# A change to a kernel

A Trainium2 kernel in raw Bass. Each change is traced through the code before it is run; then its result is given, and at the end why.

## The inputs

From the reference program:

~~~python
D_MODEL = 1024
BATCH = 1
SEQ = 512
DEPTH = 2
GLA_HEADS = 4
GLA_DK = 64
GLA_DV = 128
GLA_RANK = 16
GLA_TAU = 16.0
GLA_CHUNK = 64
DIFF_HEADS = 4
DIFF_DH = 64
DIFF_DV = 2 * DIFF_DH
Q_BLOCK = 128
REL_BUCKETS = 32
REL_MAX_DIST = 128
N_GROUPS = 4
EXPERTS_PER_GROUP = 8
N_EXPERTS = N_GROUPS * EXPERTS_PER_GROUP
TOP_K = 2
D_EXPERT = D_MODEL // 2
RMS_EPS = 1e-6
GLA_QK_W = GLA_HEADS * GLA_DK
GLA_V_W = GLA_HEADS * GLA_DV
DIFF_QK_W = DIFF_HEADS * 2 * DIFF_DH
DIFF_V_W = DIFF_HEADS * DIFF_DV
IN_SPLITS = (GLA_QK_W, GLA_QK_W, GLA_V_W, GLA_V_W, GLA_RANK, GLA_RANK,
             DIFF_QK_W, DIFF_QK_W, DIFF_V_W, D_MODEL, D_MODEL)
D_IN = GLA_QK_W * 2 + GLA_V_W * 2 + GLA_RANK * 2 + DIFF_QK_W * 2 + DIFF_V_W + D_MODEL * 2
HEAD_DIM = 64
D_MIX = D_MODEL
N_Q_HEADS = 8
N_KV_HEADS = 2
GQA_GROUP = N_Q_HEADS // N_KV_HEADS
ATTN_W = N_Q_HEADS * HEAD_DIM
KV_W = N_KV_HEADS * HEAD_DIM
N_SG_HEADS = 4
SG_W = N_SG_HEADS * HEAD_DIM
SG_CHUNK = 128
N_CONV_GROUPS = 4
def setup_inputs(seed=0):
    out = dict(first_inputs(seed))
    for name, value in second_inputs(seed + 1).items():
        if name != "x":
            out[name + "_2"] = value
    return out
def setup_inputs(seed=0):
    import zlib
    import numpy as np
    out = dict(_drawn_inputs(seed))
    spreads = {}
    factors = {'gla_b_up': 4.742,
     'gla_norm_g': 3.679,
     'diff_qnorm_g': 7.592,
     'diff_knorm_g': 8.0,
     'diff_lambda': 5.028,
     'diff_subnorm_g': 3.385,
     'b_router_group': 8.0,
     'b_router_expert': 5.876,
     'norm1_g_2': 3.873,
     'q_norm_g_2': 8.0,
     'k_norm_g_2': 8.0,
     'sg_norm_g_2': 8.0,
     'norm2_g_2': 5.01}
    for name, (base, spread) in spreads.items():
        noise = np.random.default_rng([zlib.crc32(name.encode()), seed]).standard_normal(out[name].shape)
        drawn = base * np.exp(spread * noise) if base else spread * noise
        out[name] = __import__('jax').numpy.asarray(drawn.astype(out[name].dtype))
    for name, factor in factors.items():
        out[name] = (out[name] * factor).astype(out[name].dtype)
    return out
~~~

## The kernel

This version passes the check below. Parts that the changes do not touch are left out, as marked.

~~~python
import math
from contextlib import ExitStack
import numpy as np
import concourse.bass as bass
from concourse import mybir
ALU = mybir.AluOpType
ACT = mybir.ActivationFunctionType
F32R = mybir.dt.float32r
F32 = mybir.dt.float32
I32 = mybir.dt.int32
AX_X = mybir.AxisListType.X
P = 128
D = 1024
KD = D // P
SEQ = 512
NT = SEQ // P
DEPTH = 2
EPS = 1e-6
CH = 64
NCH = SEQ // CH
GQK, GV, RANK = 256, 512, 16
BUCKETS, HEADS = 32, 4
NEXP, NGRP, EPG = 32, 4, 8
# ... lines 24 to 31 left out
NOWHERE = 4096.0
# ... lines 33 to 39 stand in the diff
BLOCKS = NEXP + EXTRA
# ... lines 41 to 59 left out
    def __init__(self, sem, per, credit=0):
        self.sem, self.per, self.credit, self.given = sem, per, credit, 0
    def more(self, k=1):
        self.given += k
        return k
    def at(self, step, n):
        return step * self.per + (self.credit + n)
# ... lines 67 to 69 left out
        self.order, self.done, self.freed = order, done, freed
        count, last, self.nth, self.banks, self.priors = {}, {}, {}, {}, {}
# ... lines 72 to 83 left out
    def by(self, name):
        return self.freed[self.order[self.index[name]][1]]
    def freed_at(self, step, name):
        return self.by(name).at(step, self.nth[name])
# ... lines 88 to 111 left out
    for tile, sums in KEYS_VALUES:
        t += [(tile, "A")] + [(name, "A") for name in sums]
# ... lines 114 to 155 left out
PAIRS = 4 * NT
# ... lines 157 to 159 left out
def filled(j):
    return [FILL[j][0]] if j in FILL and FILL[j][2] == 3 else []
def values_of(j):
    return (j - 6) // 4 if j >= 6 and j % 4 == 2 else None
# ... lines 164 to 183 stand in the diff
    for i in range(KF):
        t += [(("ug", i), "V", (2 * i + 2) % 8), (("uv", i), "V", (2 * i + 3) % 8)]
    t += [(("dn", m), "V", (2 * KF + 2 + m) % 8) for m in range(KD)]
# ... lines 187 to 204 left out
        self.at = {b[0]: n for n, b in enumerate(blocks)}
# ... lines 206 to 211 left out
        before = [last for _, last, s, _ in self.blocks[:n] if s == self.slot(name)]
# ... lines 213 to 222 left out
def program(nc, ctx, inp, out):
# ... lines 224 to 227 left out
    psum = ctx.enter_context(nc.psum_tensor("psum", [P, 8, 512], F32))
    xT = sb("xT", [P, KD, SEQ])
    at = nc.sbuf_base
    hT = sb("hT", [P, KD, SEQ])
    h_low = nc.alloc_sbuf_tensor_at("s_h_low", [P, KD, SEQ], F32R, offset=at)
    at = nc.sbuf_base
# ... lines 234 to 237 left out
    at = nc.sbuf_base
# ... lines 239 to 241 left out
    at = nc.sbuf_base
    T = sb("temps", [P, 4, 512])
    rank_high = nc.alloc_sbuf_tensor_at("s_rank_high", [P, 512], F32R, offset=at + 2048)
    at = nc.sbuf_base
    aT = sb("aT", [P, 2, NT, P])
    aT_high = nc.alloc_sbuf_tensor_at("s_aT_high", [P, 2, 512], F32R, offset=at)
    ident = sb("ident", [P, P])
# ... lines 249 to 252 left out
    at = nc.sbuf_base
    keep = sb("keep", [P, SEQ])
    keep_high = nc.alloc_sbuf_tensor_at("s_keep_high", [P, 512], F32R, offset=at)
    at = nc.sbuf_base
# ... lines 257 to 260 left out
    par = sb("par", [P, 160])
    mod = sb("mod", [P, 48])
    at = nc.sbuf_base
# ... lines 264 to 328 left out
    bq, bk, bv = U[:, 0:4], U[:, 4:6], U[:, 6].rearrange("p (t c) -> p t c", t=NT)
    su, sv = U[:, 7:9], U[:, 9:11].rearrange("p a (t c) -> p (a t) c", c=256)
    cb, cc = U[:, 11:13], U[:, 13:15]
    cos_t, sin_t, sv_raw = U[:, 15], U[:, 16], U[:, 15:17]
    bp = U[:, 17:21]
# ... lines 334 to 341 left out
    few = lamv
    squares_1 = [U[:, 22 + k, :] for k in range(4)] + [T[:, k, :] for k in range(4)]
# ... lines 344 to 354 stand in the diff
    hid_hi = [units_high[:, k, :] for k in range(6)] + [aT_high[:, 0, :], aT_high[:, 1, :], keep_high[:, :], wup_high[:, :], cact_high[:, :]]
    hid_hi += [hid_low[:, k, :] for k in range(KF - EARLY)]
    hid_lo = [h_low[:, k, :] for k in range(KD)] + [slot_rows_low[:, k, :] for k in range(KD)] + [hid_low[:, 16 + k, :] for k in range(6)]
    up_rows = [hid_low[:, k, :] for k in range(KD)], [hid_low[:, KD + k, :] for k in range(KD)]
    PA = {"b_ada": 0, "n1": 48, "n2": 56, "bup": 64, "gn": 68, "sub": 69, "qn": 70, "kn": 71}
    NPA = 72
    PB = {"f0": 0, "f1": 44, "f2": 88, "n1": 132, "n2": 140, "qn": 148, "kn": 149, "cw": 150}
# ... lines 362 to 365 left out
    def sig(name, per, credit=0):
        return Signal(sem(name), per, credit)
    TA = Tickets(ta, sig("a_tickets_done", len(ta)),
                 {"V": sig("a_freed_by_vector", counts(ta, "V"), 2 * NT - 1), "A": sig("a_freed_by_scalar", counts(ta, "A"))})
    TB = Tickets(tb, sig("b_tickets_done", len(tb), len(tb)),
                 {"V": sig("b_freed_by_vector", counts(tb, "V"), KD), "A": sig("b_freed_by_scalar", counts(tb, "A"))})
# ... lines 372 to 424 left out
    m_scattered = [sem(f"m_scattered{u}") for u in range(2)]
# ... lines 426 to 432 stand in the diff
    inverse_made = sig("b_inverse_roots", 3)
    squares_added = sig("b_squares_added", 2)
    h_low_b = sig("b_h_low", 2 * KD)
    head_squared_b = sig("b_head_squared", 5)
    query_made = sig("b_query_made", 4)
    sv_squared = sig("b_sv_squared", NT)
    sv_mean = sig("b_sv_mean", 1)
    sv_normed = sig("b_sv_normed", NT)
    max_negated_b = sig("b_negated_max", PAIRS)
    sums_inverted = sig("b_sums_inverted", 4)
    gated, convolved = sig("b_gated", 2), sig("b_convolved", 2)
# ... lines 444 to 462 left out
    def tok(t, n=1):
        return slice(t * P, (t + n) * P)
# ... lines 465 to 671 left out
                    pool.wait_ge(TA.by(("L", NT * (h - 1) - 1, 1)).sem, TA.freed_at(l, ("L", NT * (h - 1) - 1, 1)))
# ... lines 673 to 676 left out
            pool.wait_ge(TA.done.sem, TA.done_at(l, ("L", HEADS * NT - 1, 1)))
# ... lines 678 to 729 left out
            pool.wait_ge(TB.freed["V"].sem, TB.freed["V"].at(l, 0))
# ... lines 731 to 742 left out
                    pool.wait_ge(TB.done.sem, TB.done_at(l, ("par", 1)))
# ... lines 744 to 746 left out
    def _(pe):
# ... lines 748 to 777 left out
            pe.wait_ge(TA.freed["V"].sem, l * TA.freed["V"].per + 1)
            def opened(name):
                prior = TA.prior(name)
                if prior:
                    pe.wait_ge(TA.by(prior).sem, TA.freed_at(l, prior))
                else:
                    pe.wait_ge(TA.freed["V"].sem, l * TA.freed["V"].per + max(TA.bank(name), 1))
                return psum[:, TA.bank(name), :]
            def done(last):
                last.then_inc(TA.done.sem, TA.done.more())
# ... lines 788 to 792 left out
            def block_parts(name):
                n = SPLIT_A.index(name)
                pe.wait_ge(weights_high_a.sem, weights_high_a.at(l, n + 1))
                pe.wait_ge(weights_low_a.sem, weights_low_a.at(l, n + 1))
                return slot_parts(4 + n % 2), slot_parts(RA.slot(name))
# ... lines 798 to 995 left out
                        pe.wait_ge(TA.by(("T", j)).sem, TA.freed_at(l, ("T", j)))
# ... lines 997 to 1140 left out
        with pe.Fori(0, DEPTH) as l:
            pe.wait_ge(TB.freed["V"].sem, TB.freed["V"].at(l, 0))
            def opened(name):
                prior = TB.prior(name)
                if prior:
                    pe.wait_ge(TB.by(prior).sem, TB.freed_at(l, prior))
                return psum[:, TB.bank(name), :]
            def done(last):
                last.then_inc(TB.done.sem, TB.done.more())
            def block_parts(name):
                n = SPLIT_B.index(name)
                pe.wait_ge(weights_high.sem, weights_high.at(l, n + 1))
                k = KF if name[0] == "dn" else KD
                return (*(parts[:, s, 0:size_b(name)].rearrange("p (k n) -> p k n", k=k) for s in (4 + n % 2, RB.slot(name))), n)
# ... lines 1155 to 1163 left out
            h_rows = tuple([x[:, k, :] for k in range(KD)] for x in h_parts)
# ... lines 1165 to 1169 left out
            def first_tiles(names, w, cols, norm, rows=h_rows, between=(None, None)):
                outs = [opened(name) for name in names]
                for k in range(KD):
                    pe.wait_ge(h_high_b.sem, h_high_b.at(l, KD * norm + k + 1))
                    for o, c0 in zip(outs, cols):
                        mm(o, w[0][:, k, c0:c0 + P], rows[0][k], k == 0, False)
                if between[0]:
                    between[0]()
                for o, c0 in zip(outs, cols):
                    term(o, w, c0, rows, 1, TERMS)
                if between[1]:
                    between[1]()
                pe.wait_ge(h_low_b.sem, h_low_b.at(l, KD * (norm + 1)))
                for o, c0 in zip(outs, cols):
                    done(term(o, w, c0, rows, 2, TERMS))
            def token_sums(name, added, norm):
                o = opened(name)
                pe.wait_ge(squares_added.sem, squares_added.at(l, norm + 1))
                for t in range(NT):
                    last = mm(o[:, t:t + 1], added[:, tok(t)], ones[:, 0:1], True, True)
                done(last)
# ... lines 1191 to 1203 left out
            def rope_swap(x):
                o = opened(("sw", x))
                if x == 0:
                    pe.wait_ge(rope_in.sem, rope_in.at(l, 3 * 16))
                raw = ("kk",) if x == 0 else ("q", x - 1)
                pe.wait_ge(TB.by(raw).sem, TB.freed_at(l, raw))
                done(mm(o, swap, T[:, 3, :] if x == 0 else bq[:, x - 1, :], True, True))
            pe.wait_ge(params_in_b.sem, params_in_b.at(l, 10 * 16))
# ... lines 1212 to 1222 stand in the diff
            o = opened(("vt",))
            pe.wait_ge(TB.by(("v",)).sem, TB.freed_at(l, ("v",)))
            for t in range(NT):
                last = pe.transpose(o[:, tok(t)], v_raw[:, tok(t)], ident[:])
            done(last)
            w = block_parts(("in", 0))
# ... lines 1229 to 1244 left out
            def weighted_values(i):
                o = opened(("pv", i))
                settle(pe)
                for c in range(2):
                    last_turned = ("T", NT * i + NT - 1, c)
                    pe.wait_ge(TB.by(last_turned).sem, TB.freed_at(l, last_turned))
                if i == 0:
                    pe.wait_ge(TB.by(("vt",)).sem, TB.freed_at(l, ("vt",)))
                for k in range(NT):
                    for c in range(2):
                        last = mm(o[64 * c:64 * c + 64, :], bv[:, k, 64 * (i // 2):64 * (i // 2) + 64], bwT[c][:, k, :], k == 0, k == NT - 1)
                done(last)
# ... lines 1257 to 1267 left out
            for j in range(PAIRS + 3):
                if j < PAIRS:
                    i, t = divmod(j, NT)
                    if t == 0:
                        pe.wait_ge(query_made.sem, query_made.at(l, i + 1))
                    if i % 2 == 0 and t == 0:
                        pe.wait_ge(TB.by(("k", i // 2)).sem, TB.freed_at(l, ("k", i // 2)))
                    banks = [opened(("L", j, c)) for c in range(2)]
# ... lines 1276 to 1281 stand in the diff
                    name, a, b = FILL[j]
                    w = block_parts(("in", 2 if name[0] in ("sv", "cb") else 3))
                    o = opened(name) if a == 0 else psum[:, TB.bank(name), :]
                    for n in range(a, b):
                        last = term(o, w, (256 if name[0] in ("cx", "cb") else 0) + P * name[1], h_rows, n)
                    if b == 3:
                        done(last)
                if j == PAIRS + 2:
                    w = block_parts(("wo", 0))
                    low_of_block(w)
                    outs = []
# ... lines 1293 to 1307 stand in the diff
                    if kind == "ws":
                        pe.wait_ge(tables_in.sem, tables_in.at(l, 6 * 16))
                        for h in range(4):
                            last = pe.transpose(o[:, tok(h)], wsr[:, h, :], ident[:])
                    elif kind == "svt":
                        x = BESIDE[j][1]
                        pe.wait_ge(TB.by(("sv", 1)).sem, TB.freed_at(l, ("sv", 1)))
# ... lines 1315 to 1362 left out
        pe.wait_ge(TB.freed["V"].sem, DEPTH * TB.freed["V"].per + KD)
# ... lines 1364 to 1368 left out
    def _(ve):
# ... lines 1370 to 1383 left out
        ve.memset(sc[:, 39:40], 0.0).then_inc(TA.freed["V"].sem, 2 * NT - 1)
        with ve.Fori(0, DEPTH) as l:
            linkA.given = 0
            def link(ins):
                ins.then_inc(linkA.sem, linkA.more())
                ve.wait_ge(linkA.sem, linkA.at(l, linkA.given))
            def done(name):
                ve.wait_ge(TA.done.sem, TA.done_at(l, name))
                return psum[:, TA.bank(name), :]
            def inverse_of_root(name):
                root = norm_roots[NORMS.index(name)]
                ve.wait_ge(TA.by(name).sem, TA.freed_at(l, name))
                link(ve.reciprocal(root, root))
                return root
# ... lines 1398 to 1401 left out
            def add_ada(j):
                o = done(("ada", j))[:, 0:P]
                if j in (0, 4):
                    ins = ve.tensor_copy(T[:, 0, 0:P], o)
                else:
                    ve.wait_ge(TA.by(("ada", j - 1)).sem, TA.freed_at(l, ("ada", j - 1)))
                    ins = ve.tensor_tensor(T[:, 0, 0:P], o, T[:, 0, 0:P], ALU.add)
# ... lines 1409 to 1417 left out
            ve.tensor_scalar(stat[:, 0:4], done(("n1",))[:, 0:4], 1.0 / D, EPS, ALU.mult, ALU.add).then_inc(TA.by(("n1",)).sem, TA.by(("n1",)).more())
# ... lines 1419 to 1422 left out
            ve.tensor_copy(par[:, 0:NPA], done(("par",))[:, 0:NPA]).then_inc(TA.by(("par",)).sem, TA.by(("par",)).more())
            ve.wait_ge(TA.by(("par",)).sem, TA.freed_at(l, ("par",)))
# ... lines 1425 to 1432 left out
                    ins.then_inc(TA.by(("nb",)).sem, TA.by(("nb",)).more())
# ... lines 1434 to 1544 left out
                        ve.wait_ge(TA.done.sem, TA.done_at(l, ("T", i - 2)))
# ... lines 1546 to 1551 left out
                                                                      ALU.add, ALU.max, sc[:, 8 + 2 * b + c:9 + 2 * b + c]).then_inc(TA.by(("L", i, c)).sem, TA.by(("L", i, c)).more())
                    ve.wait_ge(TA.by(("L", i, 1)).sem, TA.freed_at(l, ("L", i, 1)))
# ... lines 1554 to 1589 left out
            def add_square(k):
                ve.wait_ge(x_squared.sem, x_squared.at(l, NT + k + 1))
                ins = ve.tensor_tensor(U[:, 0, :], U[:, 0, :], U[:, k, :], ALU.add)
                if k < KD - 1:
                    link(ins)
                else:
                    ins.then_inc(squares_added_a.sem, squares_added_a.more())
# ... lines 1597 to 1605 left out
            ve.tensor_scalar(stat[:, 0:4], done(("n2",))[:, 0:4], 1.0 / D, EPS, ALU.mult, ALU.add).then_inc(TA.by(("n2",)).sem, TA.by(("n2",)).more())
# ... lines 1607 to 1766 left out
            for t in range(NT):
                if t < NT - 1:
                    add_rows(t + 1)
                for i in (2 * t, 2 * t + 1):
                    o = done(("yt", i))
                    for f in range(4):
                        k = 4 * (i % 2) + f
                        ins = ve.scalar_tensor_tensor(out=xT[:, k, tok(t)], in0=o[:, tok(f)], scalar=mod[:, 40 + k:41 + k], in1=xT[:, k, tok(t)], op0=ALU.mult, op1=ALU.add)
                    ins.then_inc(TA.by(("yt", i)).sem, TA.by(("yt", i)).more())
        ve.wait_ge(params_in.sem, (DEPTH + 1) * params_in.per)
        ve.wait_ge(TA.freed["V"].sem, DEPTH * TA.freed["V"].per + (2 * NT - 1))
        ve.memset(sc[:, 39:40], 0.0).then_inc(TB.freed["V"].sem, KD)
# ... lines 1779 to 1785 stand in the diff
                ins.then_inc(linkB.sem, linkB.more())
                ve.wait_ge(linkB.sem, linkB.at(l, linkB.given))
            def done(name):
                ve.wait_ge(TB.done.sem, TB.done_at(l, name))
                return psum[:, TB.bank(name), :]
            def inverse_of_root(which, sums):
# ... lines 1792 to 1813 stand in the diff
                ins = ve.tensor_tensor(squares[0], squares[0], squares[k], ALU.add)
                if k < KD - 1:
                    ins.then_inc(linkS, 1)
                    links[0] += 1
# ... lines 1818 to 1834 stand in the diff
                ve.wait_ge(TB.by(("sw", x)).sem, TB.freed_at(l, ("sw", x)))
                turned = ve.tensor_tensor(place, place, T[:, 2, :], ALU.add)
                if x == 0:
                    link(turned)
                else:
                    turned.then_inc(query_made.sem, query_made.more())
                    ve.wait_ge(query_made.sem, query_made.at(l, x))
                ve.wait_ge(root_taken_b.sem, root_taken_b.at(l, 2 + x))
                inverse = ve.reciprocal(few[:, 112 + 8 * x:120 + 8 * x], few[:, 72 + 8 * x:80 + 8 * x])
                if x == 0:
                    inverse.then_inc(inverse_made.sem, inverse_made.more())
# ... lines 1846 to 1852 stand in the diff
                ve.wait_ge(TB.by(("pv", i)).sem, TB.freed_at(l, ("pv", i)))
                ve.tensor_tensor(bq[:, i, :], bq[:, i, :], o, ALU.mult).then_inc(TB.by(("rb", i)).sem, TB.by(("rb", i)).more())
            for j in range(PAIRS + 3):
                if j < PAIRS:
                    i, t = divmod(j, NT)
                    b = 2 * (j % 2)
                    ve.wait_ge(TB.done.sem, TB.done_at(l, ("L", j, 1)))
                    link(ve.tensor_reduce(few[:, 152 + b:154 + b], psum[:, b:b + 2, :], AX_X, ALU.max))
                    r = 120 + 8 * i + 2 * t
                    ve.scalar_tensor_tensor(out=few[:, 156 + b:158 + b], in0=few[:, 152 + b:154 + b], scalar=-1.0, in1=few[:, r:r + 2],
                                            op0=ALU.mult, op1=ALU.mult).then_inc(max_negated_b.sem, max_negated_b.more())
                if j >= 4 and j % NT == 0:
                    i = j // NT - 1
# ... lines 1866 to 1885 stand in the diff
                    o = done(name)
                    ve.tensor_tensor(T[:, 2 + x, :].rearrange("p (t s) -> p t s", t=NT), o.rearrange("p (t s) -> p t s", t=NT),
                                     bsb[:, x:x + 1, :].to_broadcast([P, NT, P]), ALU.add).then_inc(TB.by(name).sem, TB.by(name).more())
                    ve.wait_ge(TB.by(name).sem, TB.freed_at(l, name))
                    ve.wait_ge(TB.by(("su", x)).sem, TB.freed_at(l, ("su", x)))
                    ve.tensor_tensor(su[:, x, :], T[:, 2 + x, :], su[:, x, :], ALU.mult).then_inc(gated.sem, gated.more())
                if j == PAIRS + 2:
# ... lines 1893 to 1899 stand in the diff
                    for t in range(NT):
                        ve.scalar_tensor_tensor(out=sv[:, t, :], in0=sv[:, t, :], scalar=few[:, 24 + t:25 + t], in1=gvb, op0=ALU.mult, op1=ALU.mult).then_inc(sv_normed.sem, sv_normed.more())
                if j in (4, 11):
# ... lines 1903 to 1908 stand in the diff
                if j == 15:
                    for x in range(2):
                        ve.wait_ge(TB.by(("cb", x)).sem, TB.freed_at(l, ("cb", x)))
                        ve.tensor_tensor(cb[:, x, :], T[:, x, :], cb[:, x, :], ALU.mult).then_inc(convolved.sem, convolved.more())
                for k in MIX_SPLIT.get(j, ()):
                    ve.wait_ge(mix_high.sem, mix_high.at(l, MIX_ORDER.index(k) + 1))
                    ve.tensor_tensor(h_low[:, k, :], mix[k], h_hi[:, k, :].bitcast(F32), ALU.subtract).then_inc(mix_low.sem, mix_low.more())
            for m in range(KD):
                ve.tensor_tensor(xT[:, m, :], done(("wo", m)), xT[:, m, :], ALU.add).then_inc(TB.by(("wo", m)).sem, TB.by(("wo", m)).more())
# ... lines 1918 to 1926 stand in the diff
            def low_hidden(k):
                ve.wait_ge(hidden_high.sem, hidden_high.at(l, k + 1))
                ve.tensor_tensor(hid_lo[k], hid[k], hid_hi[k].bitcast(F32), ALU.subtract).then_inc(hidden_low.sem, hidden_low.more())
# ... lines 1930 to 1944 left out
            for k in range(EARLY, KF):
# ... lines 1946 to 1955 stand in the diff
    @block.scalar
    def _(ae):
        def copy(o, i, scale=None):
            return ae.activation(o, i, ACT.Copy) if scale is None else ae.activation(o, i, ACT.Copy, scale=scale)
# ... lines 1960 to 1966 left out
        with ae.Fori(0, DEPTH) as l:
            settle(ae)
            before = ae.value_load(cells[0:1, 0:1], min_val=0, max_val=BLOCKS)
            def done(name):
                ae.wait_ge(TA.done.sem, TA.done_at(l, name))
                return psum[:, TA.bank(name), :]
            def squares(first, ready, rows=hT):
                for k in range(KD):
                    ready(k)
                    ae.activation(rows[:, k, :], xT[:, k, :], ACT.Square).then_inc(x_squared.sem, x_squared.more())
# ... lines 1977 to 1998 left out
                ae.wait_ge(TA.freed["V"].sem, l * TA.freed["V"].per + (2 * t + 1))
                ae.activation(hT[:, :, tok(t)], xT[:, :, tok(t)], ACT.Square).then_inc(x_squared.sem, x_squared.more())
            ae.wait_ge(TA.by(("n1",)).sem, TA.freed_at(l, ("n1",)))
# ... lines 2002 to 2008 left out
                    ae.wait_ge(TA.by(("nb",)).sem, TA.freed_at(l, ("nb",)))
# ... lines 2010 to 2088 left out
                    ae.wait_ge(TA.by(("L", 11, 1)).sem, TA.freed_at(l, ("L", 11, 1)))
# ... lines 2090 to 2097 left out
                        copy(wT[:, :, tok(j % NT)], o.rearrange("p (k s) -> p k s", k=NT)).then_inc(TA.by(("T", j)).sem, TA.by(("T", j)).more())
# ... lines 2099 to 2106 left out
                        ae.wait_ge(TA.by(("L", 15, 1)).sem, TA.freed_at(l, ("L", 15, 1)))
# ... lines 2108 to 2139 left out
            ae.wait_ge(TA.by(("n2",)).sem, TA.freed_at(l, ("n2",)))
# ... lines 2141 to 2151 left out
            def copy_x(number, u):
                ae.wait_ge(m_x_turned.sem, m_x_turned.at(number, u + 1))
                ae.wait_ge(m_in_read[1].sem, m_in_read[1].at(number, u - 1))
                for k in range(4):
                    for j in range(2):
                        slots, f = slice(P * k + CAP * j, P * k + CAP * j + CAP), 4 * j + k
                        ins = ae.activation(xsT[u % 2][:, k, CAP * j:CAP * j + CAP], psum[:, 2, slots], ACT.Identity,
# ... lines 2159 to 2185 left out
            for t in range(NT):
                for c in range(2):
                    rows = ys_rows[c * SEQ + t * P:c * SEQ + (t + 1) * P, :]
                    ae.dma_start(y01[t][c], rows).then_inc(y_loaded[t].sem, y_loaded[t].more(16))
        with ae.Fori(0, DEPTH) as l:
            def done(name):
                ae.wait_ge(TB.done.sem, TB.done_at(l, name))
                return psum[:, TB.bank(name), :]
# ... lines 2194 to 2203 stand in the diff
                last = {name: last for name, last, *_ in RB.blocks}[SPLIT_B[n - 2]]
                if n >= 2:
                    ae.wait_ge(TB.done.sem, TB.done_at(l, last))
# ... lines 2207 to 2219 stand in the diff
                name = ("kk",) if x == 0 else ("q", x - 1)
                o = done(name)
                if x >= 2:
                    ae.wait_ge(TB.done.sem, TB.done_at(l, ("ss", x - 2)))
                ae.activation(T[:, x % 2, :], o, ACT.Square).then_inc(head_squared_b.sem, head_squared_b.more())
                if x == 0:
                    take(name, T[:, 3, :], par[:, PB["kn"]:PB["kn"] + 1])
                else:
                    take(name, bq[:, x - 1, :], sc[:, 7:8])
# ... lines 2229 to 2244 stand in the diff
            head_root(1)
# ... lines 2246 to 2253 left out
            for j in range(PAIRS + 3):
                if j < PAIRS:
                    i, t = divmod(j, NT)
                    b = 2 * (j % 2)
                    ae.wait_ge(max_negated_b.sem, max_negated_b.at(l, j + 1))
                    for c in range(2):
                        if j >= 2:
                            ae.wait_ge(TB.done.sem, TB.done_at(l, ("T", j - 2, c)))
                        r = 120 + 8 * i + 2 * t + c
# ... lines 2263 to 2271 stand in the diff
                    i, t = divmod(j - 2, NT)
                    o = done(("T", j - 2, 0))
# ... lines 2274 to 2279 stand in the diff
                    x = BESIDE[j][1]
                    take(BESIDE[j], U[:, 9 + x, :])
                    ae.wait_ge(TB.by(BESIDE[j]).sem, TB.freed_at(l, BESIDE[j]))
                    for t in (2 * x, 2 * x + 1):
                        ae.activation(v_raw[:, 256 * (t % 2):256 * (t % 2) + 256], sv[:, t, :], ACT.Square, accum_out=few[:, 12 + t:13 + t]).then_inc(sv_squared.sem, sv_squared.more())
# ... lines 2285 to 2293 left out
                        ae.wait_ge(TB.done.sem, TB.done_at(l, ("cb", 1)))
                    if k < 4:
                        ae.wait_ge(TB.by(("rb", k)).sem, TB.freed_at(l, ("rb", k)))
# ... lines 2297 to 2306 left out
                copy(up_rows[0][k], xT[:, k, :], par[:, PB["n2"] + k:PB["n2"] + k + 1]).then_inc(h_high_b.sem, h_high_b.more())
# ... lines 2308 to 2333 left out
    for s, who in ((linkA, "A"), (linkB, "B")):
        assert s.given == LINKS[who], (who, s.given)
    for s in (TA.done, TB.done, router_scaled, token_roots, squares_added_a, selected_ahead, *TA.freed.values(), *TB.freed.values(), params_in, router_bias_in, mod_ready, x_squared, root_taken,
# ... lines 2337 to 2343 stand in the diff
_INS = ["x", "c", "w_ada", "b_ada", "norm1_g", "norm2_g", "w_in", "gla_w_up", "gla_b_up", "gla_norm_g", "diff_qnorm_g", "diff_knorm_g",
# ... lines 2345 to 2347 left out
def kernel(**inputs):
# ... lines 2349 to 2352 left out
    rope, swap = rope_tables()
    given = {name: np.ascontiguousarray(inputs[name]) for name in _INS}
    given.update(buckets=bucket_table(), rope=rope, swap=swap)
# ... lines 2356 to 2362 left out
~~~

## The check

Each version is built for the chip and then run in the instruction-level simulator with its race detector on. The run must end, and the outputs must be finite and agree with the reference within bounds. A version can fail by a data race, a semaphore race, a deadlock, NaN or inf, wrong values, a read of memory that it has not written, or a refusal by the build. The simulator fills memory that was never written with NaN and refuses most reads of bytes that still belong to an earlier tile.

## Change 1, to the kernel above

~~~diff
--- before.py
+++ after.py
@@ -33,7 +33,7 @@
 REL_W = 896
 REL_N = 1024
 SCRATCH = 6144
-LINKS = {"A": 185, "B": 78}
+LINKS = {"A": 185, "B": 81}
 CAP = 64
 EXTRA = 16
 EARLY = 11
@@ -164,20 +164,20 @@
 def spread_of(j):
     return values_of(j - 1) if j - 1 < PAIRS + 2 else None
 def order_b():
-    t = [(("par", 0), "V"), (("par", 1), "V"), (("n1",), "V"), (("nb", 0), "V")]
-    t += [(("kk",), "A"), (("su", 0), "A"), (("v",), "A"), (("ss", 0), "V"), (("sw", 0), "V"), (("su", 1), "A"), (("vt",), "A")]
+    t = [(("par", 0), "V"), (("par", 1), "V"), (("n1",), "V"), (("kk",), "A"), (("su", 0), "V"), (("v",), "A"), (("nb", 0), "A")]
+    t += [(("ss", 0), "V"), (("sw", 0), "V"), (("su", 1), "V"), (("vt",), "A")]
     t += [(("q", 0), "A"), (("rk",), "V"), (("q", 1), "A"), (("ss", 1), "V"), (("sw", 1), "V"), (("q", 2), "A"), (("ss", 2), "V"), (("sw", 2), "V")]
     t += [(("q", 3), "A"), (("ss", 3), "V"), (("sw", 3), "V"), (("k", 0), "A"), (("k", 1), "A"), (("ss", 4), "V"), (("sw", 4), "V")]
     for j in range(PAIRS + 3):
         if j < PAIRS:
             t += [(("L", j, c), "A", 2 * (j % 2) + c) for c in range(2)]
-        if spread_of(j) is not None:
-            t += [(("rb", spread_of(j)), "V", 6)]
-        t += [(name, "V" if name[0] == "cx" else "A", 7) for name in filled(j)]
         if values_of(j) is not None:
             t += [(("pv", values_of(j)), "A", 6)]
         if 2 <= j < PAIRS + 2:
             t += [(("T", j - 2, 0), "A", 4), (("T", j - 2, 1), "V", 5)]
+        if spread_of(j) is not None:
+            t += [(("rb", spread_of(j)), "V", 6)]
+        t += [(name, "A" if name[0] == "sv" else "V", 7) for name in filled(j)]
         if j in BESIDE:
             t += [(BESIDE[j], "V" if BESIDE[j][0] == "mix" else "A", 6)]
     t += [(("rb", 3), "V", 7)] + [(("wo", m), "V", m % 6) for m in range(KD)] + [(("n2",), "V", 6), (("nb", 1), "V", 7)]
@@ -344,11 +344,14 @@
     squares_2 = [U[:, 16 + k, :] for k in range(KD)]
     up_t = U[:, 22:26]
     hid = [hT[:, k, :] for k in range(KD)] + [slot_rows[:, k, :] for k in range(KD)] + [U[:, 16 + k, :] for k in range(6)]
+    token_factor_1 = keep[:]
+    eps_scaled = few[:, 192:196]
     product = [T[:, x, :] for x in range(2)]
     token_factor = T[:, 3, :]
     mix = [bq[:, i, :] for i in range(4)] + [su[:, i, :] for i in range(2)] + [cb[:, i, :] for i in range(2)]
     h_hi = parts[:, 3, :].rearrange("p (k s) -> p k s", k=KD)
     h_parts = (h_hi, h_low)
+    in_rows = [h_hi[:, k, :] for k in range(KD)], [h_low[:, k, :] for k in range(KD)]
     mix_parts = h_parts
     dq_hi = [hid_low[:, 8 + k, :] for k in range(HEADS)]
     dq_low = [units_high[:, 2 + k, :] for k in range(HEADS)]
@@ -426,7 +429,7 @@
     params_in_b = sig("b_params_in", 10 * 16, 10 * 16)
     tables_in = sig("b_tables_in", 6 * 16)
     rope_in = sig("b_rope_in", 3 * 16)
-    h_made_b, h_high_b = sig("b_h_made", KD - 1), sig("b_h_high", 2 * KD)
+    h_high_b = sig("b_h_high", 2 * KD)
     weights_high, weights_low = sig("b_weights_high", len(SPLIT_B)), sig("b_weights_low", len(SPLIT_B))
     x_squared_b = sig("b_x_squared", 2 * KD)
     root_taken_b = sig("b_root", 8)
@@ -1212,11 +1215,10 @@
             for c in range(2):
                 o = opened(("par", c))
                 done(pe.transpose(o[:, 0:NPB[c]], prow_b[c][0:NPB[c], :], ident[0:NPB[c], 0:NPB[c]]))
-            token_sums(("n1",), squares_1[0], 0)
+            w = block_parts(("in", 1))
+            first_tiles((("kk",), ("su", 0), ("v",)), w, (0, 256, P), 0, h_rows, (None, lambda: token_sums(("n1",), squares_1[0], 0)))
             pe.wait_ge(inverse_made.sem, inverse_made.at(l, 1))
             spread(("nb", 0), 8, 1)
-            w = block_parts(("in", 1))
-            first_tiles((("kk",), ("su", 0), ("v",)), w, (0, 256, P), 0)
             head_sums(0)
             rope_swap(0)
             fm_parts(("su", 1), w, 256 + P)
@@ -1276,6 +1278,15 @@
                     for c in range(2):
                         rows = slice(64 * c, 64 * c + 64)
                         done(mm(banks[c], bq[rows, i, tok(t)], bk[rows, i // 2, :], True, True))
+                if values_of(j) is not None and j < PAIRS + 2:
+                    weighted_values(values_of(j))
+                if 2 <= j < PAIRS + 2:
+                    for c in range(2):
+                        o = opened(("T", j - 2, c))
+                        pe.wait_ge(TB.by(("L", j - 2, c)).sem, TB.freed_at(l, ("L", j - 2, c)))
+                        for k in range(NT):
+                            last = pe.transpose(o[:, tok(k)], bp[:, 2 * (j % 2) + c, tok(k)], ident[:])
+                        done(last)
                 if spread_of(j) is not None:
                     spread_inverse(spread_of(j))
                 if j in FILL:
@@ -1293,15 +1304,8 @@
                     for m in range(AHEAD - 1):
                         outs.append(opened(("wo", m)))
                         output_part(outs[m], w, m, range(6))
-                if values_of(j) is not None:
+                if j == PAIRS + 2:
                     weighted_values(values_of(j))
-                if 2 <= j < PAIRS + 2:
-                    for c in range(2):
-                        o = opened(("T", j - 2, c))
-                        pe.wait_ge(TB.by(("L", j - 2, c)).sem, TB.freed_at(l, ("L", j - 2, c)))
-                        for k in range(NT):
-                            last = pe.transpose(o[:, tok(k)], bp[:, 2 * (j % 2) + c, tok(k)], ident[:])
-                        done(last)
                 if j in BESIDE:
                     kind = BESIDE[j][0]
                     o = opened(BESIDE[j])
@@ -1779,7 +1783,7 @@
         links = [0]
         for l in range(DEPTH):
             linkB.given = 0
-            for s in (TB.freed["V"], inverse_made, h_made_b, h_low_b, query_made, sv_mean, max_negated_b, sums_inverted, gated, convolved,
+            for s in (TB.freed["V"], inverse_made, h_low_b, query_made, sv_mean, max_negated_b, sums_inverted, gated, convolved,
                       sv_normed, mix_low, hidden_made, hidden_low, up_mixed):
                 s.given = 0
             def link(ins):
@@ -1792,22 +1796,9 @@
                 ve.tensor_scalar(few[:, 0:4], done(sums)[:, 0:4], 1.0 / D, EPS, ALU.mult, ALU.add).then_inc(TB.by(sums).sem, TB.by(sums).more())
                 ve.wait_ge(root_taken_b.sem, root_taken_b.at(l, 1 if which == 0 else 8))
                 ve.reciprocal(few[:, 8:12], few[:, 4:8]).then_inc(inverse_made.sem, inverse_made.more())
-            def norm(sums, gain):
-                name = ("nb", 0)
-                inverse_of_root(0, sums)
-                o = done(name)
-                for m in range(KD):
-                    ins = ve.scalar_tensor_tensor(out=hT[:, m, :], in0=xT[:, m, :], scalar=par[:, gain + m:gain + m + 1], in1=o, op0=ALU.mult, op1=ALU.mult)
-                    if m < KD - 1:
-                        ins.then_inc(h_made_b.sem, h_made_b.more())
-                    else:
-                        ins.then_inc(TB.by(name).sem, TB.by(name).more())
-                for m in range(KD):
-                    ve.wait_ge(h_high_b.sem, h_high_b.at(l, m + 1))
-                    ve.tensor_tensor(h_low[:, m, :], hT[:, m, :], h_hi[:, m, :].bitcast(F32), ALU.subtract).then_inc(h_low_b.sem, h_low_b.more())
-            def low_of_rows(m):
-                ve.wait_ge(h_high_b.sem, h_high_b.at(l, KD + m + 1))
-                ve.scalar_tensor_tensor(out=up_rows[1][m], in0=xT[:, m, :], scalar=par[:, PB["n2"] + m:PB["n2"] + m + 1], in1=up_rows[0][m].bitcast(F32),
+            def low_of_rows(which, rows, gain, m):
+                ve.wait_ge(h_high_b.sem, h_high_b.at(l, KD * which + m + 1))
+                ve.scalar_tensor_tensor(out=rows[1][m], in0=xT[:, m, :], scalar=par[:, gain + m:gain + m + 1], in1=rows[0][m].bitcast(F32),
                                         op0=ALU.mult, op1=ALU.subtract).then_inc(h_low_b.sem, h_low_b.more())
             def add_square(squares, l, norm, k):
                 ve.wait_ge(x_squared_b.sem, x_squared_b.at(l, KD * norm + k + 1))
@@ -1818,17 +1809,26 @@
                     ve.wait_ge(linkS, links[0])
                 else:
                     ins.then_inc(squares_added.sem, 1)
-            if l == 0:
-                for k in range(1, KD):
-                    add_square(squares_1, l, 0, k)
             for c in range(2):
                 ve.tensor_copy(par[:, 88 * c:88 * c + NPB[c]], done(("par", c))[:, 0:NPB[c]]).then_inc(TB.by(("par", c)).sem, TB.by(("par", c)).more())
             ve.wait_ge(TB.by(("par", 1)).sem, TB.freed_at(l, ("par", 1)))
             link(ve.tensor_scalar(sc[:, 7:8], par[:, PB["qn"]:PB["qn"] + 1], 0.125, None, ALU.mult))
-            norm(("n1",), PB["n1"])
+            for m in range(KD):
+                low_of_rows(0, in_rows, PB["n1"], m)
+            for k in range(1, KD):
+                add_square(squares_1, l, 0, k)
+            inverse_of_root(0, ("n1",))
+            link(ve.tensor_scalar(eps_scaled, few[:, 0:4], EPS, None, ALU.mult))
+            def scaled_by_token(name, place):
+                o = done(name)
+                ve.wait_ge(TB.by(("nb", 0)).sem, TB.freed_at(l, ("nb", 0)))
+                ve.tensor_tensor(place, o, token_factor_1, ALU.mult).then_inc(TB.by(name).sem, TB.by(name).more())
+            scaled_by_token(("su", 0), su[:, 0, :])
             def rope(x):
                 place = T[:, 3, :] if x == 0 else bq[:, x - 1, :]
-                ve.tensor_scalar(few[:, 32 + 8 * x:40 + 8 * x], done(("ss", x))[:, 0:8], 1.0 / 64, EPS, ALU.mult, ALU.add).then_inc(TB.by(("ss", x)).sem, TB.by(("ss", x)).more())
+                ve.scalar_tensor_tensor(out=few[:, 32 + 8 * x:40 + 8 * x].rearrange("p (t c) -> p t c", c=2), in0=done(("ss", x))[:, 0:8].rearrange("p (t c) -> p t c", c=2),
+                                        scalar=1.0 / 64, in1=eps_scaled.rearrange("p (t c) -> p t c", c=1).to_broadcast([P, NT, 2]),
+                                        op0=ALU.mult, op1=ALU.add).then_inc(TB.by(("ss", x)).sem, TB.by(("ss", x)).more())
                 o = done(("sw", x))
                 ve.tensor_tensor(T[:, 2, :], o, sin_t, ALU.mult).then_inc(TB.by(("sw", x)).sem, TB.by(("sw", x)).more())
                 link(ve.tensor_tensor(place, place, cos_t, ALU.mult))
@@ -1846,7 +1846,9 @@
                     ve.tensor_tensor(T[:, 3, :], T[:, 3, :], done(("rk",)), ALU.mult).then_inc(TB.by(("rk",)).sem, TB.by(("rk",)).more())
                 else:
                     link(inverse)
-            for x in range(5):
+            rope(0)
+            scaled_by_token(("su", 1), su[:, 1, :])
+            for x in range(1, 5):
                 rope(x)
             def divide(i):
                 o = done(("rb", i))
@@ -1866,20 +1868,22 @@
                     a = 8 * (i % 2)
                     ve.wait_ge(TB.by(("L", j - 1, 1)).sem, TB.freed_at(l, ("L", j - 1, 1)))
                     ve.reciprocal(few[:, 176 + a:184 + a], few[:, 160 + a:168 + a]).then_inc(sums_inverted.sem, sums_inverted.more())
-                if spread_of(j) is not None:
-                    divide(spread_of(j))
-                for name in filled(j):
-                    if name[0] == "cx":
-                        x = name[1]
-                        o = done(name)
-                        ve.wait_ge(TB.by(("cc", x)).sem, TB.freed_at(l, ("cc", x)))
-                        ve.tensor_tensor(cc[:, x, :], cc[:, x, :], o, ALU.mult).then_inc(TB.by(name).sem, TB.by(name).more())
                 if 2 <= j < PAIRS + 2:
                     i, t = divmod(j - 2, NT)
                     o = done(("T", j - 2, 1))
                     if i and t == 0:
                         ve.wait_ge(TB.done.sem, TB.done_at(l, ("pv", i - 1)))
                     ve.tensor_copy(bwT[1][:, :, tok(t)], o.rearrange("p (k s) -> p k s", k=NT)).then_inc(TB.by(("T", j - 2, 1)).sem, TB.by(("T", j - 2, 1)).more())
+                if spread_of(j) is not None:
+                    divide(spread_of(j))
+                for name in filled(j):
+                    if name[0] in ("cc", "cb"):
+                        scaled_by_token(name, {"cc": cc, "cb": cb}[name[0]][:, name[1], :])
+                    if name[0] == "cx":
+                        x = name[1]
+                        o = done(name)
+                        ve.wait_ge(TB.by(("cc", x)).sem, TB.freed_at(l, ("cc", x)))
+                        ve.tensor_tensor(cc[:, x, :], cc[:, x, :], o, ALU.mult).then_inc(TB.by(name).sem, TB.by(name).more())
                 if j in BESIDE and BESIDE[j][0] == "mix":
                     x = BESIDE[j][1]
                     name = ("mix", x)
@@ -1893,7 +1897,7 @@
                     divide(3)
                 if j == 9:
                     ve.wait_ge(sv_squared.sem, sv_squared.at(l, NT))
-                    ve.tensor_scalar(few[:, 16:20], few[:, 12:16], 1.0 / 256, EPS, ALU.mult, ALU.add).then_inc(sv_mean.sem, sv_mean.more())
+                    ve.scalar_tensor_tensor(out=few[:, 16:20], in0=few[:, 12:16], scalar=1.0 / 256, in1=eps_scaled, op0=ALU.mult, op1=ALU.add).then_inc(sv_mean.sem, sv_mean.more())
                 if j == 10:
                     ve.wait_ge(root_taken_b.sem, root_taken_b.at(l, 7))
                     link(ve.reciprocal(few[:, 24:28], few[:, 20:24]))
@@ -1903,6 +1907,7 @@
                     x = int(j == 11)
                     w = [par[:, PB["cw"] + 2 * tap + x:PB["cw"] + 2 * tap + x + 1] for tap in range(3)]
                     ve.wait_ge(TB.by(("cx", x)).sem, TB.freed_at(l, ("cx", x)))
+                    link(ve.tensor_tensor(cc[:, x, :], cc[:, x, :], token_factor_1, ALU.mult))
                     link(ve.tensor_scalar(T[:, x, :], cc[:, x, :], w[1], None, ALU.mult))
                     link(ve.scalar_tensor_tensor(out=T[:, x, 1:SEQ], in0=cc[:, x, 0:SEQ - 1], scalar=w[0], in1=T[:, x, 1:SEQ], op0=ALU.mult, op1=ALU.add))
                     link(ve.scalar_tensor_tensor(out=T[:, x, 0:SEQ - 1], in0=cc[:, x, 1:SEQ], scalar=w[2], in1=T[:, x, 0:SEQ - 1], op0=ALU.mult, op1=ALU.add))
@@ -1918,9 +1923,9 @@
                 if m >= 2:
                     add_square(squares_2, l, 1, m - 1)
                 if m >= 1:
-                    low_of_rows(m - 1)
+                    low_of_rows(1, up_rows, PB["n2"], m - 1)
             add_square(squares_2, l, 1, KD - 1)
-            low_of_rows(KD - 1)
+            low_of_rows(1, up_rows, PB["n2"], KD - 1)
             inverse_of_root(1, ("n2",))
             ve.tensor_copy(token_factor, done(("nb", 1))).then_inc(TB.by(("nb", 1)).sem, TB.by(("nb", 1)).more())
             ve.wait_ge(TB.by(("nb", 1)).sem, TB.freed_at(l, ("nb", 1)))
@@ -1946,10 +1951,6 @@
                 low_hidden(k)
             for m in range(KD):
                 ve.tensor_tensor(xT[:, m, :], done(("dn", m)), xT[:, m, :], ALU.add).then_inc(TB.by(("dn", m)).sem, TB.by(("dn", m)).more())
-                if l < DEPTH - 1 and m >= 2:
-                    add_square(squares_1, l + 1, 0, m - 1)
-            if l < DEPTH - 1:
-                add_square(squares_1, l + 1, 0, KD - 1)
         for j in range(8):
             ve.wait_ge(out_turned, j + 1)
             ve.tensor_copy(flat(hT[:, 2 * (j // 2):2 * (j // 2) + 2])[:, 512 * (j % 2):512 * (j % 2) + 512], psum[:, j, :]).then_inc(out_copied, 1)
@@ -2194,10 +2195,6 @@
             def take_root(freed, out, mean):
                 ae.wait_ge(TB.by(freed).sem, TB.freed_at(l, freed))
                 ae.activation(few[:, out:out + mean[1]], few[:, mean[0]:mean[0] + mean[1]], ACT.Sqrt).then_inc(root_taken_b.sem, root_taken_b.more())
-            def squares(place, ready):
-                for k in range(KD):
-                    ready(k)
-                    ae.activation(place[k], xT[:, k, :], ACT.Square).then_inc(x_squared_b.sem, x_squared_b.more())
             def high_part(n):
                 s, size = RB.slot(SPLIT_B[n]), size_b(SPLIT_B[n])
                 ae.wait_ge(weights_in_b[s], RB.landed(l, SPLIT_B[n], ("up",)))
@@ -2207,13 +2204,6 @@
                 else:
                     ae.wait_ge(TB.done.sem, l * TB.done.per + (TB.index[last] + 1))
                 copy(parts[:, 4 + n % 2, 0:size], ring[:, s, 0:size]).then_inc(weights_high.sem, weights_high.more())
-            def h_high_part():
-                for k in range(KD):
-                    if k < KD - 1:
-                        ae.wait_ge(h_made_b.sem, h_made_b.at(l, k + 1))
-                    else:
-                        ae.wait_ge(TB.by(("nb", 0)).sem, TB.freed_at(l, ("nb", 0)))
-                    copy(h_hi[:, k, :], hT[:, k, :]).then_inc(h_high_b.sem, h_high_b.more())
             def take(name, place, scale=None):
                 copy(place, done(name), scale).then_inc(TB.by(name).sem, TB.by(name).more())
             def take_head(x):
@@ -2229,16 +2219,21 @@
             def head_root(x):
                 take_root(("ss", x), 72 + 8 * x, (32 + 8 * x, 8))
             high_part(0)
-            squares(squares_1, lambda k: ae.wait_ge(TB.freed["V"].sem, TB.freed["V"].at(l, k + 1 - KD)))
+            ae.wait_ge(TB.by(("par", 1)).sem, TB.freed_at(l, ("par", 1)))
+            for k in range(KD):
+                copy(h_hi[:, k, :], xT[:, k, :], par[:, PB["n1"] + k:PB["n1"] + k + 1]).then_inc(h_high_b.sem, h_high_b.more())
+            for k in range(KD):
+                ae.activation(squares_1[k], xT[:, k, :], ACT.Square).then_inc(x_squared_b.sem, x_squared_b.more())
             take_root(("n1",), 4, (0, 4))
-            h_high_part()
             high_part(1)
             take_head(0)
-            take(("su", 0), su[:, 0, :])
             take(("v",), v_raw)
+            take(("nb", 0), token_factor_1)
             head_root(0)
-            take(("su", 1), su[:, 1, :])
-            take(("vt",), bv[:, :, :].rearrange("p t c -> p (t c)"))
+            o = done(("vt",))
+            for t in range(NT):
+                ins = copy(bv[:, t, :], o[:, tok(t)], few[:, 8 + t:9 + t])
+            ins.then_inc(TB.by(("vt",)).sem, TB.by(("vt",)).more())
             high_part(2)
             take_head(1)
             take_head(2)
@@ -2263,9 +2258,6 @@
                         s = 160 + 8 * (i % 2) + 2 * t + c
                         ae.activation(bp[:, b + c, :], psum[:, b + c, :], ACT.Exp, bias=few[:, 156 + b + c:157 + b + c], scale=few[:, r:r + 1],
                                       accum_out=few[:, s:s + 1]).then_inc(TB.by(("L", j, c)).sem, TB.by(("L", j, c)).more())
-                for name in filled(j):
-                    if name[0] != "cx":
-                        take(name, {"cc": cc, "cb": cb, "sv": sv_raw}[name[0]][:, name[1], :])
                 if values_of(j) is not None:
                     take(("pv", values_of(j)), bq[:, values_of(j), :])
                 if 2 <= j < PAIRS + 2:
@@ -2274,6 +2266,9 @@
                     if i and t == 0:
                         ae.wait_ge(TB.done.sem, TB.done_at(l, ("pv", i - 1)))
                     copy(bwT[0][:, :, tok(t)], o.rearrange("p (k s) -> p k s", k=NT)).then_inc(TB.by(("T", j - 2, 0)).sem, TB.by(("T", j - 2, 0)).more())
+                for name in filled(j):
+                    if name[0] == "sv":
+                        take(name, sv_raw[:, name[1], :])
                 if j in BESIDE and BESIDE[j][0] == "ws":
                     take(("ws",), wsT.rearrange("p h c -> p (h c)"))
                 if j in BESIDE and BESIDE[j][0] == "svt":
@@ -2337,7 +2332,7 @@
               h_scaled, root_inverse, squares_summed, z_negabs, z_log, decay_summed, decay_exp, keys_queries_decayed, end_keys_made,
               head_squared, head_normed, lambda_dots, lambda_exp, max_negated, exps_made, weights_made, router_exp,
               router_diff, selected, routed, more_blocks, y_summed, h_high_a, h_low_a, weights_high_a, weights_low_a, params_in_b,
-              tables_in, rope_in, h_made_b, h_high_b, weights_high, weights_low, x_squared_b, root_taken_b, inverse_made, h_low_b,
+              tables_in, rope_in, h_high_b, weights_high, weights_low, x_squared_b, root_taken_b, inverse_made, h_low_b,
               head_squared_b, query_made, sv_squared, sv_mean, sv_normed, max_negated_b, sums_inverted, gated, convolved,
               mix_high, mix_low, up_centre, up_mixed, up_silu, hidden_made, hidden_high, hidden_low):
         assert s.given == s.per, (s.sem, s.given, s.per)
~~~

### Trace

1. The hunks, in order.
- `LINKS["B"]` goes 78 → 81.
- `order_b`: `n1`, `kk`, `su 0`, `v`, `nb 0` are reordered. `su 0`, `su 1`, `cc`, `cb` become V-freed and `nb 0` A-freed. In the pair loop `pv` and `T` precede `rb` and the fills.
- New names: `token_factor_1 = keep[:]`, `eps_scaled = few[:, 192:196]`, `in_rows`.
- `h_made_b` goes. PE runs `first_tiles` with `token_sums` inside it, then `nb 0`.
- PE moves `weighted_values` and the `T` transposes ahead of the spread and fills.
- VectorE: `norm` goes, `low_of_rows` is generalised, squares are added at the layer start, `eps_scaled` and `scaled_by_token` appear, head and sv eps use `eps_scaled`, and `rope` is split around `su 1`.
- VectorE pair loop: `T` comes earlier, `cc`/`cb` are scaled, one conv link is added per x.
- ScalarE: `h_hi` is copied from `xT`, squares follow, `nb 0` is taken into `keep`, `vt` is scaled by `few[:, 8+t]`, and fills take only `sv`.

2. Link count. One link is added for `eps_scaled` and one in the conv block, which runs at j = 4 and 11. The removed `norm` had none. 78 + 1 + 2 = 81. `add_square` uses `linkS`. The count holds.

3. Other signal totals. `h_low_b` gets 8 from `low_of_rows(0, ...)` and 8 from `low_of_rows(1, ...)`, which is 2*KD. `h_high_b` gets 8 + 8. `inverse_made` gets `n1`, rope 0 and `n2`, three. These match their per values.

4. Can ScalarE read `xT` too early now that the per-k wait is gone? It waits for the freeing of `("par", 1)`. The `dn` adds of layer 0 raise the same V semaphore before that count, so the count requires all of them. In layer 0 the credit KD arrives after VectorE's wait on all of TA's frees. The same wait protects `parts[:, 3]`, since the PE transposes `par` after the earlier layer's matmuls. Closed by `ae.wait_ge(TB.by(("par", 1)).sem, ...)`.

5. `h_low` shares bytes with `hT`, whose last PE readers are the `dn` matmuls. VectorE writes it after `done(("par", c))`, later in PE order; the Trainium skill's TensorE page states that matmuls complete in program order. `in_rows[0]` is written by ScalarE before each `h_high_b` count. No conflict remains.

6. `squares_1` covers U[22..25] and T[0..3]. `take_head(0)` writes T[0] only after `done(("kk",))`, and the PE finishes `kk` after `token_sums` has waited on `squares_added`. T[3] is likewise safe.

7. `keep` is also `hid_hi[8]`. Layer 1 writes it after `done(("nb", 0))`, which the PE finishes after layer 0's `dn` reads. Its first reader, `scaled_by_token`, waits on `nb 0` freed by A. ScalarE frees `kk`, `v`, `nb 0` in ticket order.

8. Arithmetic. With unscaled rows q', the normalised form needs mean(q'^2) + EPS*(ms + EPS), and `eps_scaled` is `few[:, 0:4] * EPS` after EPS was added. `vt` has tokens on partitions, so `few[:, 8+t]` is the right scale. `cc` gets one factor at its take and the second in the conv link, for `cc*cx`. Values agree. The size of `few` is in lines left out.

9. Ticket order against PE order: `par 0`, `par 1`, `n1` (inside `first_tiles`), `kk`, `su 0`, `v`, `nb 0`, `ss 0`, `sw 0`, `su 1`, `vt`, `q 0`, `rk`. The done order agrees.

10. V-freed order at the layer head. Tickets count V frees as par 0 (1), par 1 (2), n1 (3), su 0 (4), ss 0 (5), sw 0 (6), su 1 (7), rk (8), ss 1 (9). VectorE frees par 0, par 1, n1, su 0, then runs `rope(0)`: ss 0 (5), sw 0 (6), and at its end `done(("rk",))`, multiply, `then_inc(TB.by(("rk",)).sem, ...)` (7). Only afterwards comes `scaled_by_token(("su", 1), su[:, 1, :])` (8). Do the two orders agree? No: 7 and 8 are exchanged. `more()` takes no name, so the totals still match and the closing assert is silent.

11. Who waits for the freeing of `su 1`? The next tenant of its bank, through `opened`: `pe.wait_ge(TB.by(prior).sem, TB.freed_at(l, prior))`. The bank rule is in lines left out; if banks without a number run round eight, `su 1` is entry 9, bank 1, and entry 17, `("ss", 2)`, is next there. Its wait asks for count 7, met by the `rk` multiply while VectorE may still have to read `su 1` from bank 1.

12. Does anything else order `ss 2` after that read? Between `rk` and `ss 2` the PE opens q 1 (bank 5, prior `v`, A), ss 1 (bank 6, prior `nb 0`, A), sw 1 (bank 7, prior `ss 0`, V 5), q 2 (bank 0, prior `sw 0`, V 6). None needs count 8. `head_sums(2)` needs squares from `take_head(2)`, which waits for q 1 and `ss 0` done and stands before `head_root(1)`, the first ScalarE wait on a VectorE result after `su 1`. The first V wait at 8 is `ss 3` on `rk`'s bank, later. PE lines 1229 to 1244 are left out, though the ticket order fixes their sequence. So the PE write to bank 1 is not ordered with the VectorE read.

13. Could time hide it? `q 1` is a long run of matmuls and the `su 1` multiply follows `rk` at once, so the accesses probably do not overlap; yet no semaphore orders them. The Trainium skill's PSUM page says that a TensorE write and a VectorE read on one bank and quadrant must be kept apart by a semaphore.

14. Deadlock by `rope(0)` waiting for `rk` before `su 1` is freed? The PE reaches `rk` by opening vt (prior n1), q 0 (prior kk), rk (prior su 0), all freed already. No cycle.

15. Pair loop. V frees per j are T1, rb, fills, mix in both lists; A frees are L, pv, T0, sv, beside in both. At j = 18 `pv 3` still follows the `wo` parts. `weighted_values(0)` at j = 6 needs T 3, made at j = 5. These agree.

16. Weighing. The one break is the exchanged free of `su 1` and `rk`, leaving bank reuse by `ss 2` unordered with VectorE's read. It should appear in the first layer as a PSUM data race. What could spare it is an unseen bank assignment or a detector that sees only actual overlap.

Verdict before the run: it fails with a data race (chance of passing: 27 in 100).

### Result

The version failed with a data race.

~~~text
PsumBankConflict: PSUM bank conflict (core 0): PE WRITE(psum) and the earlier DVE READ(psum) both use PSUM bank 1, partitions 0-31, and nothing orders them: the earlier instruction is DVE instruction #1444 and engine PE is only synchronized with DVE instructions through #1443.
Prior Instruction I-11063 : DVE TensorTensor wait:S[b_freed_by_scalar]>=3 out=[dt.float32@s_units_set+4096:[[16384, 128], [1, 512]]] in=[dt.float32@psum_set+512:[[4096, 128], [1, 512]], dt.float32@s_keep_set:[[512, 128], [1, 512]]] op=AluOpType.mult  update:S[b_freed_by_vector]++1
Current Instruction I-5735 :  PE Matmult wait:S[b_head_squared]>=R[PE_tmp_5732] out=[dt.float32@psum_set+512:[[4096, 128], [1, 2]]] in=[dt.float32@s_halves_set:[[128, 128], [64, 2]], dt.float32@s_temps_set:[[2048, 128], [1, 128]]] start_tensor_calc=True stop_tensor_calc=True tile_size=(128, 128) tile_position=(0, 0) 
~~~

## Trying a fix

Steps 10 to 12 found it: DVE #1444 reads `su 1` from bank 1 into `U[:, 8]` (offset 4096); the PE write is `ss 2`, synchronised only through #1443, likely the `rk` multiply. Freeing `su 1` before `rk` restores ticket order; the PE already makes them so.

~~~diff
--- before.py
+++ after.py
@@ -1844,10 +1844,9 @@
                 if x == 0:
                     inverse.then_inc(inverse_made.sem, inverse_made.more())
+                    scaled_by_token(("su", 1), su[:, 1, :])
                     ve.tensor_tensor(T[:, 3, :], T[:, 3, :], done(("rk",)), ALU.mult).then_inc(TB.by(("rk",)).sem, TB.by(("rk",)).more())
                 else:
                     link(inverse)
-            rope(0)
-            scaled_by_token(("su", 1), su[:, 1, :])
-            for x in range(1, 5):
+            for x in range(5):
                 rope(x)
             def divide(i):
~~~

VectorE now frees `sw 0`, `su 1`, `rk` in ticket order, so the count 7 that `ss 2` awaits belongs to the `su 1` read. The wait for `su 1` inside `rope(0)` closes no cycle, since the PE makes that tile without `rk`. No total changes. The printed pair-loop frees agree with the list in both engines. What remains is a later fault hidden by this one, in left-out lines or reused buffers. Chance of passing: 82 in 100.

The patched version passed the check.

The run confirms that the PE's later write to bank 1 is now ordered behind VectorE's read of `su 1`; the patched version was not run on a chip. The patch cures the fault. It gives up taking `rk` before `su 1`; the `rk` multiply's own wait for `done(("rk",))` already covered `done(("su", 1))`, since the PE finishes `su 1` first. Moving the `su 1` ticket behind `rk`, with the PE's calls, would be another place; that was not tried, and it rests on left-out lines about when the weight blocks are last used. The change's other hunks were not tested alone.

## Why change 1 failed

The deciding rule comes from the code: `more()` carries no name, so a count stands for its ticket's tile only while the engine's frees on that counter occur in ticket order. Before the change ScalarE freed `su 1`, after `v` and before `vt`, as its tickets stood.

A run on the chip could go wrong: the Trainium skill's PSUM page says such a collision is not arbitrated, raises an error and mostly gives wrong reads.

The trace in hindsight. The forecast before the first run was right. Step 10 decided it by finding the two frees exchanged; steps 11 and 12 found the pair that the message names. Step 4's "all of TA's frees" is too wide, since the printed wait names `TA.freed["V"]` alone. Step 11 assumed the rule for unnumbered banks, which is left out; the bank in the message supports it. Step 12 left PE lines unseen; the message confirms that nothing there orders the pair. The fault showed in the first layer, as step 16 expected. Step 13's "probably do not overlap" is an estimate that no run settles: if VectorE lags, the PE can be released just before the read. The doubt about a detector that sees only actual overlap is settled: the message objects to missing order. The patched version passed with the two frees put back in ticket order, which bears out step 10.

To carry over. When a tile's freeing moves to another engine, or tickets or frees change their order on one unnamed counter, list that engine's frees in issue order and compare them with the ticket order. An exchange of two leaves the totals and the closing assert intact; it does harm where a wait for the earlier ticket's count is all that orders a reuse of its tile's bank.
